# A change to a kernel

A Trainium2 kernel in raw Bass. Each change is traced through the code before it is run; then its result is given, and at the end why.

## The inputs

From the reference program:

~~~python
D_MODEL = 1024
BATCH = 1
SEQ = 512
DEPTH = 2
DEC_BATCH = 8
DEC_SEQ = 8
PAST_LEN = 4096
PAGE_SIZE = 128
N_MIXERS = 2
N_HGRN_LAYERS = (DEPTH + 1) // 2
N_S5_LAYERS = DEPTH // 2
HGRN_HEAD_DIM = 128
HGRN_HEADS = D_MODEL // HGRN_HEAD_DIM
HGRN_CHUNK = 32
S5_GROUP_CH = 16
S5_GROUPS = D_MODEL // S5_GROUP_CH
S5_STATE = 64
S5_DT_MIN = 1e-3
S5_DT_MAX = 1e-1
D_FF = 2816
MACARON_SCALE = 0.5
EPS = 1e-6
GATE_FLOOR = 1e-30
kernel_name = "hgrn2_s5_macaron_hybrid_step"
_drawn_inputs = setup_inputs
def setup_inputs(seed: int = 0) -> dict:
    key = jax.random.key(seed)
    ks = iter(jax.random.split(key, 32))
    f32 = jnp.float32
    def nrm(shape, scale):
        return jax.random.normal(next(ks), shape, f32) * scale
    def gain(shape):
        return 1.0 + nrm(shape, 0.02)
    D, F = D_MODEL, D_FF
    G, GC, P = S5_GROUPS, S5_GROUP_CH, S5_STATE
    H, K = HGRN_HEADS, HGRN_HEAD_DIM
    NA, NB = N_HGRN_LAYERS, N_S5_LAYERS
    return {
        "x_prompt": nrm((BATCH, SEQ, D), 1.0),
        "x_sample": nrm((DEC_BATCH, DEC_SEQ, D), 1.0),
        "state_hgrn": nrm((NA, DEC_BATCH, H, K, K), 0.3),
        "state_s5_re": nrm((NB, DEC_BATCH, G, P), 0.1),
        "state_s5_im": nrm((NB, DEC_BATCH, G, P), 0.1),
        "ln_ffn1": gain((DEPTH, D)),
        "ffn1_w_in": nrm((DEPTH, D, 2 * F), D ** -0.5),
        "ffn1_w_out": nrm((DEPTH, F, D), F ** -0.5),
        "ln_mix": gain((DEPTH, D)),
        "ln_ffn2": gain((DEPTH, D)),
        "ffn2_w_in": nrm((DEPTH, D, 2 * F), D ** -0.5),
        "ffn2_w_out": nrm((DEPTH, F, D), F ** -0.5),
        "hgrn_lb_logits": nrm((DEPTH, D), 0.1),
        "hgrn_w_in": nrm((NA, D, 4 * D), D ** -0.5),
        "hgrn_gnorm": gain((NA, K)),
        "hgrn_w_out": nrm((NA, D, D), D ** -0.5),
        "s5_a_re": -0.5 + nrm((NB, G, P), 0.01),
        "s5_a_im": jnp.pi * jnp.arange(P, dtype=f32) + nrm((NB, G, P), 0.01),
        "s5_log_dt": jax.random.uniform(next(ks), (NB, G), f32, math.log(S5_DT_MIN), math.log(S5_DT_MAX)),
        "s5_b_re": nrm((NB, G, P, GC), (2 * GC) ** -0.5),
        "s5_b_im": nrm((NB, G, P, GC), (2 * GC) ** -0.5),
        "s5_c_re": nrm((NB, G, GC, P), (2 * P) ** -0.5),
        "s5_c_im": nrm((NB, G, GC, P), (2 * P) ** -0.5),
        "s5_d": nrm((NB, D), 1.0),
        "s5_w_glu": nrm((NB, D, 2 * D), D ** -0.5),
        "ln_final": gain((D,)),
    }
def setup_inputs(seed=0):
    import zlib
    import numpy as np
    out = dict(_drawn_inputs(seed))
    spreads = {}
    factors = {'ln_ffn1': 3.681,
     'ln_ffn2': 5.747,
     'hgrn_gnorm': 15.982,
     's5_a_re': 16.727,
     's5_c_re': 24.504,
     's5_c_im': 24.648,
     'ln_final': 7.822}
    for name, (base, spread) in spreads.items():
        noise = np.random.default_rng([zlib.crc32(name.encode()), seed]).standard_normal(out[name].shape)
        drawn = base * np.exp(spread * noise) if base else spread * noise
        out[name] = __import__('jax').numpy.asarray(drawn.astype(out[name].dtype))
    for name, factor in factors.items():
        out[name] = (out[name] * factor).astype(out[name].dtype)
    return out
~~~

## The kernel

This version passes the check below. Parts that the changes do not touch are left out, as marked.

~~~python
from contextlib import ExitStack
import concourse.bass as bass
from concourse import mybir
F32 = mybir.dt.float32
F32R = mybir.dt.float32r
I32 = mybir.dt.int32
U8 = mybir.dt.uint8
ALU = mybir.AluOpType
ACT = mybir.ActivationFunctionType
D_MODEL = 1024
SEQ = 512
DEC_BATCH = 8
# ... lines 13 to 15 left out
GROUPS = 64
GROUP_CH = 16
# ... lines 18 to 20 left out
P = 128
# ... lines 22 to 26 left out
NK = D_MODEL // P
# ... lines 28 to 34 stand in the diff
FORM_OF = (0, 1, 4, 2, 5, 3, 6)
HALVINGS = (1, 2, 4, 8, 16, 32, 64)
LEVELS = 1 + len(HALVINGS)
SAMPLE_LEVELS = 4
LIFT = 8
BLOCKS = T // LIFT
PROMPT_BLOCKS = SEQ // LIFT
ST = GROUPS // 2
ST_CT = ST // NK
# ... lines 44 to 48 left out
        self.kind, self.name, self.pairs, self.kt, self.cols = kind, name, pairs, kt, cols
        self.size = kt * cols * P
        self.pair0, self.tile0 = at["pair"], at["tile"]
# ... lines 52 to 58 left out
def phases():
    at = {"pair": 0, "tile": 0}
    out = []
    def ffn(name):
        f0 = 0
        for g, n in enumerate(FAST_GROUPS if name in FAST else F_GROUPS):
            if name in FAST:
                up = Phase("sup", (name, g), 0, NK, 2, at)
                up.units, up.v0 = n, FAST.index(name) * UNITS + f0
            else:
                up = Phase("up", (name, g), n // 2, NK, 2, at)
# ... lines 70 to 81 left out
class Chain:
    def __init__(self, eng, sem):
        self.eng, self.sem, self.base, self.n = eng, sem, 0, 0
# ... lines 85 to 92 left out
    def settle(self):
        done, self.base, self.n = self.n, self.base + self.n, 0
        return done
def build_trunk(nc, x_prompt, x_sample, state_hgrn, state_s5_re, state_s5_im, ln_ffn1, ffn1_w_in, ffn1_w_out,
# ... lines 97 to 124 left out
    eps_t = sb("eps_t", [P, 1])
    table = sb("table", [P, 1])
# ... lines 127 to 133 left out
    rho8 = sb("rho8", [P, ST])
# ... lines 135 to 207 left out
    TABLE = 4 * ST * PROMPT_BLOCKS
# ... lines 209 to 211 left out
    tab_c = sb("tab_c", [P, ST, PROMPT_BLOCKS], at=table_at)
    tab_s = sb("tab_s", [P, ST, PROMPT_BLOCKS], at=table_at + TABLE)
    tab_r = sb("tab_r", [P, ST, PROMPT_BLOCKS], at=table_at + 2 * TABLE)
    tab_t = sb("tab_t", [P, ST, PROMPT_BLOCKS // 2], at=table_at - TABLE // 2)
# ... lines 216 to 218 left out
    band = sb("band", [P, 2 * P - GROUP_CH], at=band_at)
# ... lines 220 to 277 left out
    def sem(name):
        return ctx.enter_context(nc.semaphore(name))
    with ctx:
# ... lines 281 to 300 left out
        free = [sem(f"free{s}") for s in range(2)]
# ... lines 302 to 372 left out
        band_done = sem("band_done")
# ... lines 374 to 391 left out
        a_ld = [sem(f"a_ld{b}") for b in range(2)]
        b_ld = [sem(f"b_ld{b}") for b in range(2)]
        d_ld = [sem(f"d_ld{b}") for b in range(3)]
        sum1_done = [sem(f"sum1_done{b}") for b in range(2)]
        sum3_done = [sem(f"sum3_done{b}") for b in range(2)]
# ... lines 397 to 399 left out
        prod_done = sem("prod_done")
# ... lines 401 to 406 stand in the diff
        form_ready = sem("form_ready")
        up_at, at = {}, 0
        for p in PH:
            if p.kind == "up":
# ... lines 411 to 415 left out
        x_at, at = {}, 0
        for p in PH:
            if p.fast:
                x_at[p.name] = at
# ... lines 420 to 432 stand in the diff
# ... lines 433 to 444 left out
        def spare_tile(ph, i, j, a):
# ... lines 446 to 451 stand in the diff
            return s_raw6[v % 3][:] if f == 6 else s_raw[v % 2][f // 2][:, f % 2]
# ... lines 453 to 483 left out
        def level_halves(ap, n):
            half = HALVINGS[n - 1]
# ... lines 486 to 492 left out
        def _(sp):
# ... lines 494 to 521 left out
            def load_pair(ph, i):
                for j in range(2):
# ... lines 524 to 533 left out
                    else:
                        for r in range(2):
                            k0, k1 = r * ph.kt // 2, (r + 1) * ph.kt // 2
# ... lines 537 to 552 stand in the diff
                        for s in range(2):
                            sp.wait_ge(full[s], glu_ph.tile0 + 2 * glu_ph.pairs - 1)
                near = first or after_glu
# ... lines 556 to 559 left out
                sp.dma_start(raw_of(v, 0), w[0][:, :, 0, f, :]).then_inc(a_ld[v % 2], 16)
                if v >= 3:
                    sp.wait_ge(prod_done, 7 * (v - 3) + 7)
# ... lines 563 to 574 stand in the diff
                sp.dma_start(raw_of(v, 4), w[0][:, :, 1, f, :]).then_inc(b_ld[v % 2], 16)
# ... lines 576 to 589 left out
            def spread_taps(ct):
                for t in range(LIFT):
                    at = (LIFT - 1 - t) * GROUP_CH
                    src = kz_d[ct, :, :, at:at + P].rearrange("g c q -> c g q")
                    sp.dma_start(wi_d[ct, t * GROUP_CH:(t + 1) * GROUP_CH], src).then_inc(wi_st_done, 16)
# ... lines 595 to 614 left out
            for ph in PH:
# ... lines 616 to 630 left out
                elif makes_s5:
                    for i in range(ph.pairs):
# ... lines 633 to 639 stand in the diff
                            sp.wait_ge(ssq_done, 3 * NK + 1)
# ... lines 641 to 646 left out
                elif ph.kind == "glu":
# ... lines 648 to 667 left out
                    for r, s in enumerate((re_s, im_s)):
                        v = s[0].rearrange("b g p -> b (g p)").rearrange("b (s q) -> (b s) q", q=P)
# ... lines 670 to 677 stand in the diff
                        if v < 6:
                            spread_taps(v - 2)
                        elif 8 <= v < 12:
                            spread_taps(v - 4)
# ... lines 682 to 688 stand in the diff
                        load_pair(ph, i)
                elif ph.kind == "hgrn_out":
# ... lines 691 to 694 left out
                    load_unit(0)
                    load_unit(1)
# ... lines 697 to 717 left out
        def _(pool):
            nc.gpsimd.memset(ident[:], 0.0).then_inc(begun, 1)
            nc.gpsimd.memset(ones[:], 1.0).then_inc(consts, 1)
            nc.gpsimd.memset(eps_t[:], EPS).then_inc(consts, 1)
# ... lines 722 to 731 left out
                                    pattern=[[-DEC_SEQ, DEC_BATCH]], channel_multiplier=1).then_inc(consts, 1)
# ... lines 733 to 742 stand in the diff
            act.dma_start(x_rows[:, 0:CHUNKS, 0:w], x_v[:, :, 0:w]).then_inc(x_in, 16)
            act.dma_start(x_rows[0:SAMPLE, CHUNKS, :], x_sample.rearrange("b t d -> (b t) d")).then_inc(x_in, 16)
            lam_rows = s5_a_re[0].rearrange("g p -> (g p)").rearrange("(s q) -> s q", q=P)
            act.dma_start(lam_in[0:ST, :], lam_rows).then_inc(lam_ld, 16)
            lam_rows = s5_a_im[0].rearrange("g p -> (g p)").rearrange("(s q) -> s q", q=P)
            act.dma_start(lam_in[ST:2 * ST, :], lam_rows).then_inc(lam_ld, 16)
            act.dma_start(dt_in[2 * ST:3 * ST, :], s5_log_dt[0].rearrange("(s g) -> s g", g=2)).then_inc(lam_ld, 16)
            def split(ph, j, i, prev, i_prev, k0=0):
                if prev is not None:
# ... lines 752 to 754 left out
                    elif prev.kind == "glu":
                        for s in range(2):
                            act.wait_ge(full[s], i_prev * 2 + (prev.tile0 + j + 1))
                    elif prev.cols == 2:
                        act.wait_ge(full[1], i_prev * 2 + (prev.tile0 + j + 1))
                    else:
                        act.wait_ge(full[j], i_prev + (prev.tile0 + 1))
# ... lines 762 to 778 left out
            def norm_tile(r, m, taken):
                gain, fill = NORMS[r]
                act.wait_ge(*taken)
                if r:
                    act.wait_ge(ssq_done, m + (r - 1) * NK)
                act.wait_ge(begun, 1)
                if fill is not None:
                    nc.scalar.activation(cols(h_hi, m), cols(x, m), ACT.Copy, scale=vec[:, bass.ds(m + gain, 1)])\
                        .then_inc(h_hi_done, 1)
                if r:
                    nc.scalar.activation(sq[:], cols(x, m), ACT.Square).then_inc(sq_done, 1)
                if r == len(NORMS) - 1:
# ... lines 791 to 808 stand in the diff
                nc.scalar.activation(hi_group(g), raw_group(v, g), ACT.Copy).then_inc(s_hi_done, 1)
            def form_tile(r, m, taken):
                q, (p, odd) = FORMED.index(r), divmod(m, 2)
                gain = vec[:, NORMS[r][0] + m:NORMS[r][0] + m + 1]
                act.wait_ge(*taken)
                act.wait_ge(ssq_done, m + (r - 1) * NK)
                if odd:
# ... lines 816 to 820 left out
                    nc.scalar.activation(r_odd[:, 0:2], halves(cols(x, m)), ACT.Copy, scale=gain).then_inc(raw_done, 1)
# ... lines 822 to 827 left out
                if not odd:
                    act.wait_ge(form_done, 16 * q + 4 * p + 1)
                    nc.scalar.activation(hf_hi[:, p, 0:2], r_even[:, 0:2], ACT.Copy).then_inc(form_hi_done, 1)
                elif p < KP - 1:
                    act.wait_ge(form_done, 16 * q + 4 * p + 4)
                    nc.scalar.activation(hf_hi[:, p, 2:7], r_odd[:], ACT.Copy).then_inc(form_hi_done, 1)
                else:
                    act.wait_ge(form_done, 16 * q + 4 * p + 2)
                    nc.scalar.activation(hf_hi[:, p, 2:5], r_odd[:, 0:3], ACT.Copy).then_inc(form_hi_done, 1)
                    act.wait_ge(form_done, 16 * q + 4 * p + 4)
                    nc.scalar.activation(hf_hi[:, p, 5:7], r_odd[:, 3:5], ACT.Copy).then_inc(form_hi_done, 1)
            def sup(n, ph):
                base, down_ph, was = up_at[ph.name], PH[n + 1], PH[n - 1]
                def gate_high(vl):
                    act.wait_ge(g_full, base + vl + 1)
                    nc.scalar.activation(cols(fg_hi, vl), ft_g[:], ACT.Copy).then_inc(g_hi_done, 1)
                for vl in range(ph.units):
# ... lines 845 to 849 left out
                    else:
                        act.wait_ge(form_done, 16 * (v // UNITS + 1))
                    nc.scalar.activation(fau[:, 0:HALF], bank_of(v, 0), ACT.Copy).then_inc(snap_done, 1)
# ... lines 853 to 857 left out
                    nc.scalar.activation(fe[:], bank_of(v, 2), ACT.Copy).then_inc(snap_done, 1)
# ... lines 859 to 950 left out
                def unit(i, j, last=False):
                    u = i * 2 + (base + j)
                    t = i * 2 + (ph.tile0 + j)
                    piece = ct0 is not None and not last
                    if ct0 is None or j or isinstance(i, int) and i == 0:
                        split_next(n, ph, j, i, last)
                    if piece and j == 0:
                        c_piece(i + ct0)
                    if ph is PH[0] and j == 0 and isinstance(i, int) and i == 0:
                        take_rstd()
                    elif ph.name[1] == 0 and j == 0 and isinstance(i, int) and i == 0:
                        root(READS[(ph.kind, ph.name)])
                    act.wait_ge(free[0], t + 1)
                    act.wait_ge(g_full, u)
                    nc.scalar.activation(t_s[:], t_a[:], ACT.Silu).then_inc(silu_done, 1)
                    act.wait_ge(g_full, u + 1)
                    act.wait_ge(begun, 1)
                    nc.scalar.activation(cols(g_hi, i * 2 + j), t_g[:], ACT.Copy).then_inc(g_hi_done, 1)
                    if piece and j == 1:
                        split(ph, 1, i + 1, ph, i)
                        store_c(i + ct0)
                        store_b_and_taps(i + ct0)
# ... lines 973 to 979 left out
            def lift(i, j):
                m = i * 2 + j
                if not isinstance(i, int) or i:
                    act.wait_ge(u_st[j], i * 16)
                nc.scalar.activation(u_in[j][:], lifted(cols(x, m)), ACT.Copy,
                                     scale=vec[:, bass.ds(m + NORMS[4][0], 1)]).then_inc(u_in_done, 1)
                act.wait_ge(u_in_done, m + 1)
                act.wait_ge(begun, 1)
                act.dma_start(u_d[m], u_in[j][:]).then_inc(u_st[j], 16)
            def ffn_down(n, ph):
                r = MAKES.get((ph.kind, ph.name))
                ct0 = PIECES.get((ph.kind, ph.name))
                def unit(i, j, last=False):
                    at_once = ph.kind == "hgrn_out" and isinstance(i, int) and i == 0
                    if at_once and j == 0:
                        split(ph, 0, 1, ph, 0, OUT_EARLY)
                    if not at_once:
                        split_next(n, ph, j, i, last)
                    if ct0 is not None:
                        if j == 0:
                            c_piece(i + ct0)
                        else:
                            store_c(i + ct0)
                    split_ahead(n, ph, j, last)
                    taken = (free[j], i + (ph.tile0 + 1))
                    if r in FORMED:
                        m = i * 2 + j
                        if m in (3, 5):
                            unit_high(0, m - 3)
                            unit_high(0, m - 2)
                        form_tile(r, m, taken)
                    elif r is not None:
                        norm_tile(r, i * 2 + j, taken)
                    if r == 4:
                        lift(i, j)
                    if r == 4 and last and j == 0:
                        nc.scalar.activation(table[:], eps_t[:], ACT.Sqrt)
                    if ct0 is not None and j == 1:
                        store_b_and_taps(i + ct0)
# ... lines 1019 to 1030 left out
            def fast_down(n, ph):
                r = MAKES.get((ph.kind, ph.name))
                for m in range(NK):
                    i, j = divmod(m, 2)
                    if m + 2 < NK:
# ... lines 1036 to 1043 stand in the diff
                    nc.scalar.activation(k_t[b][:], pre[:], ACT.Sigmoid, scale=-1.0).then_inc(sig_done, 1)
# ... lines 1045 to 1047 left out
                def project_g(n, b):
                    act.wait_ge(free[1], n * 2 + (ph.tile0 + 2))
                    nc.scalar.activation(s_g[b][:], pre[:], ACT.Silu).then_inc(silu_g, 1)
                def take_turned(m, bank_done, dst, done):
# ... lines 1052 to 1055 left out
                    nc.scalar.activation(dst[:].rearrange("p c q -> p (c q)"), turned_both, ACT.Copy).then_inc(done, 1)
# ... lines 1057 to 1064 left out
                def hold(m, b, n):
# ... lines 1066 to 1068 left out
                    nc.scalar.activation(level_halves(k_at(b, n + 1), n)[:, :, 1], level_halves(k_at(b, n), n)[:, :, 1],
                                         ACT.Copy).then_inc(held_done, 1)
# ... lines 1071 to 1150 left out
            def s5(n, ph):
# ... lines 1152 to 1176 left out
                def z_high(ct):
                    act.wait_ge(t3_full, ct + 1)
                    nc.scalar.activation(halves(z_hi[:, ct]), turned_back(ct), ACT.Copy).then_inc(z_hi_done, 1)
# ... lines 1180 to 1190 left out
                nc.scalar.activation(table[:], eps_t[:], ACT.Sigmoid)
                act.wait_ge(f_full, 1)
                nc.scalar.activation(fp_rows[:].rearrange("p r q -> p (r q)"), ps[0:ST, 4, 0:2 * P], ACT.Copy)\
                    .then_inc(f_done, 1)
                act.wait_ge(f_full, 2)
                nc.scalar.activation(fs_rows[:].rearrange("p r h q -> p (r h q)"), ps[:, 5, :], ACT.Copy)\
                    .then_inc(f_done, 1)
                def unit(i, j, last=False):
                    if not (isinstance(i, int) and i == 0 and j == 0):
# ... lines 1200 to 1212 stand in the diff
                    for j in range(2):
                        unit(i, j, last=i == ph.pairs - 1)
            for n, ph in enumerate(PH):
                if ph.fast:
                    fast_down(n, ph)
                else:
                    {"sup": sup, "up": ffn_up, "down": ffn_down, "hgrn_in": hgrn, "hgrn_out": ffn_down,
                     "glu": s5}[ph.kind](n, ph)
            act.wait_ge(rms_full, 1)
            nc.scalar.activation(y_rs[:, 0:CHUNKS], ps[:, 4, 0:CHUNKS], ACT.Sqrt, scale=1.0 / D_MODEL, bias=eps_t[:])
            nc.scalar.activation(y_rs[0:SAMPLE, CHUNKS:CHUNKS + 1], ps[0:SAMPLE, 4, CHUNKS:CHUNKS + 1], ACT.Sqrt,
                                 scale=1.0 / D_MODEL, bias=eps_t[0:SAMPLE]).then_inc(rms_root, 1)
# ... lines 1225 to 1231 left out
        def _(dve):
            link = Chain(dve, dve_link)
            V = nc.vector
            def norm_tile(r, m):
                gain, fill = NORMS[r]
                if fill is not None:
                    dve.wait_ge(h_hi_done, m + (fill * NK + 1))
                    V.scalar_tensor_tensor(out=cols(h_lo, m), in0=cols(x, m), scalar=vec[:, bass.ds(m + gain, 1)],
                                           in1=f32(cols(h_hi, m)), op0=ALU.mult, op1=ALU.subtract).then_inc(h_ready, 1)
                if r:
                    dve.wait_ge(ssq_done, m + (r - 1) * NK)
                    dve.wait_ge(sq_done, m + ((r - 1) * NK + 1))
                    V.tensor_tensor(ssq[:], ssq[:], sq[:], ALU.add).then_inc(ssq_done, 1)
# ... lines 1245 to 1249 left out
            def rest_next(n, ph, j, i, last):
# ... lines 1251 to 1255 left out
                elif n + 1 < len(PH) and not into_sup(n):
# ... lines 1257 to 1261 left out
            def form_rest(q, p, f0, f1, count):
                dve.wait_ge(form_hi_done, N_FORM * q + count)
                src = r_even[:, f0:f1] if f0 < 2 else r_odd[:, f0 - 2:f1 - 2]
# ... lines 1265 to 1271 stand in the diff
                if not odd:
                    V.tensor_tensor(r_even[:, 1], r_even[:, 0], r_even[:, 2], ALU.subtract).then_inc(form_done, 1)
                    add_square(r, m)
                    form_rest(q, p, 0, 2, 2 * p + 1)
                    return
                dve.wait_ge(form_done, 16 * q + 4 * p + 1)
                V.scalar_tensor_tensor(out=r_odd[:, 2], in0=r_even[:, 1], scalar=-1.0, in1=r_odd[:, 1], op0=ALU.mult,
                                       op1=ALU.subtract).then_inc(form_done, 1)
                V.tensor_tensor(r_odd[:, 3], r_odd[:, 1], r_even[:, 2], ALU.subtract).then_inc(form_done, 1)
                dve.wait_ge(form_done, 16 * q + 4 * p + 2)
                V.scalar_tensor_tensor(out=r_odd[:, 4], in0=r_odd[:, 2], scalar=-1.0, in1=r_odd[:, 0], op0=ALU.mult,
                                       op1=ALU.subtract).then_inc(form_done, 1)
                if p < KP - 1:
                    add_square(r, m)
                    form_rest(q, p, 2, 7, 2 * p + 2)
                else:
                    form_rest(q, p, 2, 5, 2 * p + 2)
# ... lines 1289 to 1310 stand in the diff
                V.tensor_tensor(lo_group(v, g), raw_group(v, g), f32(hi_group(g)), ALU.subtract).then_inc(s_lo_done, 1)
            def sup(n, ph):
# ... lines 1313 to 1331 left out
                def normalised(v):
# ... lines 1333 to 1342 stand in the diff
                    upper_sum(v)
                    reciprocal(FORMED[v // UNITS])
                    normalised(v)
                    unit_rest(v + 1, 2)
                    unit_rest(v + 1, 3)
                for vl in range(ph.units):
# ... lines 1349 to 1371 left out
                        rest(down_ph, 1, 0)
# ... lines 1373 to 1384 stand in the diff
                    V.scalar_tensor_tensor(out=halves(cols(x, m)), in0=pair(j), scalar=-0.5, in1=halves(cols(x, m)),
                                           op0=ALU.mult, op1=ALU.add).then_inc(free[j], 1)
                    if m + 2 < NK:
# ... lines 1388 to 1395 stand in the diff
                dve.wait_ge(ssq_zero, r)
# ... lines 1397 to 1428 left out
            V.tensor_copy(lam_in[2 * ST:3 * ST].rearrange("s (g p) -> s g p", g=2),
                          dt_in[2 * ST:3 * ST].unsqueeze(2).to_broadcast([ST, 2, STATE])).then_inc(dt_done, 1)
# ... lines 1431 to 1573 left out
            def rotation_start():
                for b in range(2):
                    dve.wait_ge(s_st[b], 32 * HEADS // 2 + 1)
                link(V.tensor_copy(tab_c[:, :, 0], rot8[:, 0]))
                link(V.tensor_copy(tab_s[:, :, 0], rot8[:, 1]))
            def rotation_double(n, parts=(0, 1)):
                a_c, a_s = tab_c[:, :, 0:n], tab_s[:, :, 0:n]
                b_c, b_s = (t[:, :, n - 1:n].to_broadcast([P, ST, n]) for t in (tab_c, tab_s))
                o_c, o_s, t = tab_c[:, :, n:2 * n], tab_s[:, :, n:2 * n], tab_t[:, :, 0:n]
                if 0 in parts:
                    link(V.tensor_tensor(o_c, a_c, b_c, ALU.mult))
                    link(V.tensor_tensor(t, a_s, b_s, ALU.mult))
                    link(V.tensor_tensor(o_c, o_c, t, ALU.subtract))
                if 1 in parts:
# ... lines 1588 to 1605 stand in the diff
                link(V.tensor_tensor(t2, a_i, b_i, ALU.mult))
# ... lines 1607 to 1645 left out
            def ffn_up(n, ph):
# ... lines 1647 to 1650 left out
                def unit(i, j, last=False):
                    u = i * 2 + (base + j)
                    t = i * 2 + (ph.tile0 + j)
                    rest_next(n, ph, j, i, last)
                    if ct0 is not None and not last:
                        if j == 0:
                            b_part(i + ct0)
                        else:
                            c_part(i + ct0)
                    dve.wait_ge(full[0], t + 1)
                    scaled(t_a[:], SPARE if spare_tile(ph, i, j, 0) else 0).then_inc(free[0], 1)
                    dve.wait_ge(full[1], t + 1)
                    scaled(t_b[:], 1).then_inc(free[1], 1)
                    dve.wait_ge(g_ready, u)
                    dve.wait_ge(free[1], t + 1)
                    dve.wait_ge(silu_done, u + 1)
                    V.tensor_tensor(t_g[:], t_b[:], t_s[:], ALU.mult).then_inc(g_full, 1)
                    dve.wait_ge(g_hi_done, u + 1)
                    V.tensor_tensor(cols(g_lo, i * 2 + j), t_g[:], f32(cols(g_hi, i * 2 + j)), ALU.subtract)\
                        .then_inc(g_ready, 1)
                first = 0
                if ph is PH[0]:
# ... lines 1673 to 1689 left out
                    long_powers()
# ... lines 1691 to 1718 stand in the diff
                    for j in range(2):
# ... lines 1720 to 1722 left out
                    first = 1
                if first < ph.pairs - 1:
                    with dve.Fori(first, ph.pairs - 1) as i:
# ... lines 1726 to 1735 left out
            def down(n, ph):
# ... lines 1737 to 1739 left out
                if r is not None:
# ... lines 1741 to 1749 stand in the diff
                    if at_once and j == 0:
# ... lines 1751 to 1753 left out
                    if pieces and j == 0:
                        b_part(i + ct0)
# ... lines 1756 to 1770 stand in the diff
                    if r in FORMED:
                        form_tile(r, m)
                    elif r is not None:
                        norm_tile(r, m)
                link.settle()
# ... lines 1776 to 1801 left out
            def hgrn(n_ph, ph):
# ... lines 1803 to 1807 left out
                def update(m, b, n):
                    if n == 0:
                        dve.wait_ge(gates_done, m + 1)
                        dve.wait_ge(free[0], m * 2 + (ph.tile0 + 1))
# ... lines 1812 to 1815 left out
                    half = HALVINGS[n - 1]
# ... lines 1817 to 1988 left out
            def s5(n, ph):
                link.settle()
                crossed = sq[:, 0:2 * ST * DEC_BATCH].rearrange("p (r s b) -> p r s b", r=2, b=DEC_BATCH)
                def sampled_decay():
                    by = [lam8[:, q].unsqueeze(3).to_broadcast([P, 2, ST, DEC_BATCH]) for q in range(2)]
# ... lines 1994 to 1996 left out
# ... lines 1997 to 2002 stand in the diff
                def scale_lifted(ct):
                    dve.wait_ge(u_ld[ct], 16 * LIFT)
                    u = u_lift[:, G_CT * ct:G_CT * (ct + 1), :]
                    V.tensor_tensor(u, u, rs8[:].unsqueeze(1).to_broadcast([P, G_CT, BLOCKS]), ALU.mult).then_inc(u_done, 1)
# ... lines 2007 to 2010 left out
                def states(ct):
# ... lines 2012 to 2022 left out
                    def sampled_states():
                        V.tensor_tensor(s5_fs[:, :, :, tiles].rearrange("p r b s -> p r s b"),
                                        v[:, :, :, PROMPT_BLOCKS:], sampled[:, :, tiles], ALU.add).then_inc(v_read, 1)
# ... lines 2026 to 2063 left out
                link.settle()
                clear_ssq(5)
                def unit(i, j, last=False):
                    t = i * 2 + (ph.tile0 + j)
                    m = i * 2 + j
# ... lines 2069 to 2079 stand in the diff
                    dve.wait_ge(free[0], t + 1)
                    x_m = cols(x, m).rearrange("p (n t) -> p n t", t=LIFT)
                    V.tensor_tensor(x_m, x_m, placed(rstd[:]), ALU.add).then_inc(gs_done, 1)
                    form_tile(5, m)
# ... lines 2084 to 2101 left out
        def _(pe):
# ... lines 2103 to 2192 left out
            def ffn_up(ph):
                first = reads_norm(ph) if (ph.kind, ph.name) in READS else None
# ... lines 2195 to 2282 left out
            def down(ph):
# ... lines 2284 to 2316 left out
            def hgrn(ph):
# ... lines 2318 to 2393 left out
                def step(n, b, m, last=False):
                    first = reads_norm(ph) if isinstance(n, int) and n == 0 else None
# ... lines 2396 to 2440 left out
            def s5(ph):
# ... lines 2442 to 2592 left out
~~~

## The check

Each version is built for the chip and then run in the instruction-level simulator with its race detector on. The run must end, and the outputs must be finite and agree with the reference within bounds. A version can fail by a data race, a semaphore race, a deadlock, NaN or inf, wrong values, a read of memory that it has not written, or a refusal by the build. The simulator fills memory that was never written with NaN and refuses most reads of bytes that still belong to an earlier tile.

## Change 1, to the kernel above

~~~diff
--- before.py
+++ after.py
@@ -28,7 +28,8 @@
 CHUNKS = SEQ // P
 F_GROUPS = (12, 10)
 FAST_GROUPS = (6, 8, 8)
-FAST = ("ffn2_0", "ffn2_1")
+FAST = ("ffn2_0", "ffn1_1", "ffn2_1")
+LATE = 2
 UNITS = sum(FAST_GROUPS)
 KP = 4
 FORMS = 7
@@ -401,6 +402,8 @@
         snap_done = sem("snap_done")
         post_done = sem("post_done")
         down_scaled = sem("down_scaled")
+        pool_sums = [sem(f"pool_sums{b}") for b in range(2)]
+        decay_table_done = sem("decay_table_done")
         raw_done = sem("raw_done")
         form_done = sem("form_done")
         form_hi_done = sem("form_hi_done")
@@ -420,13 +423,14 @@
                 at += NK
         COL = {"ln_ffn1": 0, "ln_mix": 16, "ln_ffn2": 32, "ln_final": 48, "lb": 56, "s5_d": 72, "gnorm": 80}
         NVEC = 81
-        NORMS = [(COL["ln_ffn1"], 0), (COL["ln_mix"], 1), (COL["ln_ffn2"], None), (COL["ln_ffn1"] + NK, 2),
+        NORMS = [(COL["ln_ffn1"], 0), (COL["ln_mix"], 1), (COL["ln_ffn2"], None), (COL["ln_ffn1"] + NK, None),
                  (COL["ln_mix"] + NK, None), (COL["ln_ffn2"] + NK, None), (COL["ln_final"], None)]
         MAKES = {("down", ("ffn1_0", 1)): 1, ("hgrn_out", ("hgrn", 0)): 2, ("down", ("ffn2_0", 2)): 3,
-                 ("down", ("ffn1_1", 1)): 4, ("glu", ("s5", 0)): 5, ("down", ("ffn2_1", 2)): 6}
-        FORMED = (2, 5)
+                 ("down", ("ffn1_1", 2)): 4, ("glu", ("s5", 0)): 5, ("down", ("ffn2_1", 2)): 6}
+        FORMED = (2, 3, 5)
+        V_LATE = LATE * UNITS
         PIECES = {("down", ("ffn1_0", 0)): 0, ("up", ("ffn1_0", 1)): NK // 2}
-        READS = {("up", ("ffn1_0", 0)): 0, ("hgrn_in", ("hgrn", 0)): 1, ("up", ("ffn1_1", 0)): 3}
+        READS = {("up", ("ffn1_0", 0)): 0, ("hgrn_in", ("hgrn", 0)): 1}
         Y_BANK = [6, 0, 2, 4, 6]
         SPARE = 3
         BROADCAST = 5
@@ -446,6 +450,9 @@
             return (ph.kind, ph.name) in READS and isinstance(i, int) and i == 0 and (j, a) == (1, 0)
         hgrn_ph = next(p for p in PH if p.kind == "hgrn_in")
         glu_ph = next(p for p in PH if p.kind == "glu")
+        POOLED = (UNITS, UNITS + 1)
+        def n_sum(v):
+            return v // 2 + 1 - sum(p <= v and p % 2 == v % 2 for p in POOLED)
         N_FORM = 2 * KP + 1
         BANKS = ((0, 6, 7), (3, 1, 2))
         def raw_of(v, f):
@@ -537,16 +544,16 @@
                             sp.dma_start(dst[:, 0, k0:k1], src[0][:, k0:k1]).then_inc(w_dma[j], 16)
             def load_unit(v):
                 q, f = divmod(v, UNITS)
-                w = ffn2_w_in[q].rearrange("(k two p) (a f c) -> two p k a f c", two=2, p=P, a=2, c=P)
+                w = (ffn2_w_in[0], ffn1_w_in[1], ffn2_w_in[1])[q].rearrange("(k two p) (a f c) -> two p k a f c", two=2, p=P, a=2, c=P)
                 first = q == 0 and v < 2
-                after_glu = q == 1 and v < UNITS + 2
+                after_glu = q == LATE and v < V_LATE + 2
                 if first:
                     sp.wait_ge(full[1], hgrn_ph.tile0 + 2 * hgrn_ph.pairs)
                     sp.wait_ge(o_full, HEADS)
                 if after_glu:
                     sp.wait_ge(z_ready, NK)
                     sp.wait_ge(f_done, 2)
-                    if v == UNITS:
+                    if v == V_LATE:
                         for j in range(2):
                             sp.wait_ge(w_ready[j], glu_ph.pair0 + glu_ph.pairs)
                     else:
@@ -563,12 +570,12 @@
                 sp.dma_start(raw_of(v, 6), w[1][:, :, 1, f, :]).then_inc(d_ld[v % 3], 16)
                 freed(1)
                 sp.dma_start(raw_of(v, 1), w[0][:, :, 1, f, :]).then_inc(a_ld[v % 2], 16)
-                if v == UNITS + 1:
+                if v == V_LATE + 1:
                     for s in range(2):
                         sp.wait_ge(full[s], glu_ph.tile0 + 2 * glu_ph.pairs)
                 freed(3)
                 sp.dma_start(raw_of(v, 3), w[1][:, :, 0, f, :]).then_inc(b_ld[v % 2], 16)
-                if v == UNITS:
+                if v == V_LATE:
                     for s in range(2):
                         sp.wait_ge(full[s], glu_ph.tile0 + 2 * glu_ph.pairs - 1)
                 freed(4)
@@ -633,7 +640,7 @@
                         load_pair(ph, i)
                         if i < NK // 2:
                             load_piece(i + PIECES[(ph.kind, ph.name)])
-                elif ph.kind == "down" and ph.name == ("ffn1_1", 1):
+                elif ph.kind == "down" and ph.name == ("ffn1_1", 2):
                     for i in range(ph.pairs):
                         load_pair(ph, i)
                         if i == 1:
@@ -670,8 +677,8 @@
                         sp.dma_start(v.rearrange("(h r) q -> r h q", h=2), fs_rows[:, r]).then_inc(f_st, 16)
                     with sp.Fori(1, ph.pairs) as i:
                         load_pair(ph, i)
-                    load_unit(UNITS)
-                    load_unit(UNITS + 1)
+                    load_unit(V_LATE)
+                    load_unit(V_LATE + 1)
                 elif ph.kind == "sup":
                     for v in range(ph.v0 + 2, ph.v0 + ph.units):
                         load_unit(v)
@@ -682,7 +689,7 @@
                 elif ph.fast:
                     load_pair(ph, 0)
                     n_up = ph.f0 + ph.kt
-                    if n_up < UNITS:
+                    if n_up < UNITS or ph.name[0] == "ffn2_0":
                         for v in range(2):
                             load_unit(FAST.index(ph.name[0]) * UNITS + n_up + v)
                     with sp.Fori(1, ph.pairs) as i:
@@ -733,10 +740,12 @@
             pool.wait_ge(consts, 7)
             nc.gpsimd.affine_select(out=own_seq[:], in_=own_seq[:], compare_op=ALU.is_ge, fill=0.0, base=DEC_SEQ - 1,
                                     pattern=[[DEC_SEQ, DEC_BATCH]], channel_multiplier=-1).then_inc(consts, 1)
-            for v in range(2 * UNITS):
+            for v in POOLED:
                 pool.wait_ge(a_ld[v % 2], 32 * (v // 2 + 1))
                 pool.wait_ge(d_ld[v % 3], 16 * (v // 3 + 1))
-                nc.gpsimd.dma_start(raw_of(v, 1), raw_of(v, 6), accum_op=ALU.add).then_inc(sum1_done[v % 2], 16)
+                nc.gpsimd.dma_start(raw_of(v, 1), raw_of(v, 6), accum_op=ALU.add).then_inc(pool_sums[v % 2], 16)
+                pool.wait_ge(b_ld[v % 2], 32 * (v // 2 + 1))
+                nc.gpsimd.dma_start(raw_of(v, 4), raw_of(v, 0), accum_op=ALU.add).then_inc(pool_sums[v % 2], 16)
         @block.scalar
         def _(act):
             x_v, w = x_prompt[0].rearrange("(c p) d -> p c d", p=P), D_MODEL // 2
@@ -791,18 +800,21 @@
                     nc.scalar.activation(cols(y_n, m), cols(x, m), ACT.Copy, scale=vec[:, bass.ds(m + gain, 1)])\
                         .then_inc(yn_done, 1)
             def unit_high(v, g):
-                if v % UNITS:
+                if v:
                     act.wait_ge(prod_done, 7 * (v - 1) + (2, 4, 6, 7)[g])
-                elif v == 0 and g == 0:
+                elif g == 0:
                     for b in range(2):
                         act.wait_ge(s_st[b], 32 * HEADS // 2 + 1)
-                if g == 0:
-                    act.wait_ge(sum1_done[v % 2], 16 * (v // 2 + 1))
+                if v in POOLED:
+                    act.wait_ge(pool_sums[v % 2], 32)
+                elif g == 0:
+                    act.wait_ge(sum1_done[v % 2], n_sum(v))
                 if g == 1:
                     act.wait_ge(b_ld[v % 2], 32 * (v // 2 + 1))
                     act.wait_ge(sums_done, 2 * v + 1)
                 if g == 2:
-                    act.wait_ge(sum3_done[v % 2], v // 2 + 1)
+                    if v not in POOLED:
+                        act.wait_ge(sum3_done[v % 2], n_sum(v))
                     act.wait_ge(sums_done, 2 * v + 2)
                 if g == 3:
                     act.wait_ge(d_ld[v % 3], 16 * (v // 3 + 1))
@@ -1036,8 +1048,21 @@
                         split(ph, j, i + 1, ph, i)
                     elif m + 2 == NK and n + 1 < len(PH) and not into_sup(n):
                         split(PH[n + 1], 0, 0, ph, None)
-                    if r is not None:
-                        norm_tile(r, m, (free[j], i + (ph.tile0 + 1)))
+                    taken = (free[j], i + (ph.tile0 + 1))
+                    if r in FORMED:
+                        if m in (3, 5):
+                            unit_high(FORMED.index(r) * UNITS, m - 3)
+                            unit_high(FORMED.index(r) * UNITS, m - 2)
+                        form_tile(r, m, taken)
+                    elif r is not None:
+                        norm_tile(r, m, taken)
+                    if r == 4:
+                        lift(i, j)
+                        if m == 1:
+                            later = rho8[:].unsqueeze(2).to_broadcast([P, ST, PROMPT_BLOCKS - 1])
+                            nc.scalar.activation(tab_r[:, :, 1:], later, ACT.Copy).then_inc(decay_table_done, 1)
+                        if m == NK - 2:
+                            nc.scalar.activation(table[:], eps_t[:], ACT.Sqrt)
             def hgrn(n_ph, ph):
                 def project_f(n, b):
                     act.wait_ge(free[1], n * 2 + (ph.tile0 + 1))
@@ -1200,13 +1225,13 @@
                         split_next(n, ph, j, i, last)
                     t = i * 2 + (ph.tile0 + j)
                     if last and j == 1:
-                        unit_high(UNITS, 0)
+                        unit_high(V_LATE, 0)
                     act.wait_ge(full[1], t + 1)
                     act.wait_ge(gs_done, i * 2 + j)
                     nc.scalar.activation(halves(rstd[:]), pair(1), ACT.Sigmoid).then_inc(free[1], 1)
                     if last and j == 1:
                         for g in range(1, 4):
-                            unit_high(UNITS, g)
+                            unit_high(V_LATE, g)
                     split_ahead(n, ph, j, last)
                     form_tile(5, i * 2 + j, (gs_done, i * 2 + (j + 1)))
                 for i in range(ph.pairs):
@@ -1265,7 +1290,7 @@
                 V.tensor_tensor(hf_lo[:, p, f0:f1], src, f32(hf_hi[:, p, f0:f1]), ALU.subtract).then_inc(form_ready, 1)
             def form_tile(r, m):
                 q, (p, odd) = FORMED.index(r), divmod(m, 2)
-                if m == 0 and q == 1:
+                if m == 0 and q == LATE:
                     dve.wait_ge(f_done, 2)
                     dve.wait_ge(f_st, 64)
                 dve.wait_ge(raw_done, NK * q + m + 1)
@@ -1289,22 +1314,27 @@
                     add_square(r, m)
                     form_rest(q, p, 5, 7, 2 * p + 3)
             def sum_three(v):
-                dve.wait_ge(a_ld[v % 2], 32 * (v // 2 + 1))
-                dve.wait_ge(b_ld[v % 2], 32 * (v // 2 + 1))
-                V.tensor_tensor(raw_of(v, 4), raw_of(v, 4), raw_of(v, 0), ALU.add).then_inc(sum3_done[v % 2], 1)
-                if v % UNITS >= 2:
+                if v in POOLED:
+                    dve.wait_ge(pool_sums[v % 2], 32)
+                else:
+                    dve.wait_ge(a_ld[v % 2], 32 * (v // 2 + 1))
+                    dve.wait_ge(d_ld[v % 3], 16 * (v // 3 + 1))
+                    V.tensor_tensor(raw_of(v, 1), raw_of(v, 1), raw_of(v, 6), ALU.add).then_inc(sum1_done[v % 2], 1)
+                    dve.wait_ge(b_ld[v % 2], 32 * (v // 2 + 1))
+                    V.tensor_tensor(raw_of(v, 4), raw_of(v, 4), raw_of(v, 0), ALU.add).then_inc(sum3_done[v % 2], 1)
+                    dve.wait_ge(sum1_done[v % 2], n_sum(v))
+                if v >= 2:
                     dve.wait_ge(prod_done, 7 * (v - 2) + 3)
-                dve.wait_ge(sum1_done[v % 2], 16 * (v // 2 + 1))
                 V.tensor_tensor(raw_of(v, 2), raw_of(v, 1), raw_of(v, 0), ALU.add).then_inc(sums_done, 1)
             def sum_fourth(v):
                 dve.wait_ge(b_ld[v % 2], 32 * (v // 2 + 1))
                 dve.wait_ge(sums_done, 2 * v + 1)
-                if v % UNITS >= 2:
+                if v >= 2:
                     dve.wait_ge(prod_done, 7 * (v - 2) + 6)
                 V.tensor_tensor(raw_of(v, 5), raw_of(v, 2), raw_of(v, 3), ALU.add).then_inc(sums_done, 1)
             def unit_rest(v, g):
-                if g == 0:
-                    dve.wait_ge(sum3_done[v % 2], v // 2 + 1)
+                if g == 0 and v not in POOLED:
+                    dve.wait_ge(sum3_done[v % 2], n_sum(v))
                 if g < 2:
                     dve.wait_ge(sums_done, 2 * v + g + 1)
                 dve.wait_ge(s_hi_done, 4 * v + g + 1)
@@ -1333,10 +1363,10 @@
                     dve.wait_ge(post_done, 3 * v + 2)
                     V.tensor_tensor(fca[:], fca[:], rstd[:], ALU.mult).then_inc(post_done, 1)
                 def first_unit(v):
-                    if v:
+                    if v == V_LATE:
                         sum_three(v + 1)
                     unit_rest(v + 1, 0)
-                    if v:
+                    if v == V_LATE:
                         sum_fourth(v + 1)
                     lower_sum(v)
                     unit_rest(v + 1, 1)
@@ -1373,12 +1403,45 @@
                     if nxt is not None:
                         unit_rest(nxt, 2)
                         unit_rest(nxt, 3)
+            def ahead(v, m):
+                if m == 2:
+                    sum_three(v)
+                    sum_fourth(v)
+                elif m in (4, 6):
+                    unit_rest(v, m - 4)
+                    unit_rest(v, m - 3)
+                elif m == NK - 1:
+                    sum_three(v + 1)
+                    sum_fourth(v + 1)
+            def tables(m):
+                if m == 0:
+                    link(V.memset(band[:], 0.0))
+                    V.memset(band[:, P - GROUP_CH:P], 1.0).then_inc(band_done, 1)
+                    V.memset(tab_r[:, :, 0:1], 0.0)
+                    rotation_start()
+                    rotation_double(1)
+                elif m == 1:
+                    rotation_double(2)
+                    rotation_double(4)
+                elif m == 2:
+                    rotation_double(8)
+                elif m == 3:
+                    rotation_length()
+                elif m == 4:
+                    rotation_double(16)
+                elif m == 5:
+                    rotation_double(32, (0,))
+                elif m == 6:
+                    rotation_double(32, (1,))
             def fast_down(n, ph):
                 r = MAKES.get((ph.kind, ph.name))
+                link.settle()
                 if r is not None:
                     clear_ssq(r)
                 for m in range(NK):
                     i, j = divmod(m, 2)
+                    if r in FORMED:
+                        ahead(FORMED.index(r) * UNITS, m)
                     dve.wait_ge(full[j], i + (ph.tile0 + 1))
                     V.tensor_tensor(pair(j), pair(j), halves(rstd[:]), ALU.mult).then_inc(down_scaled, 1)
                     dve.wait_ge(down_scaled, x_at[ph.name] + m + 1)
@@ -1388,8 +1451,12 @@
                         rest(ph, j, i + 1)
                     elif m + 2 == NK and n + 1 < len(PH) and not into_sup(n):
                         rest(PH[n + 1], 0, 0)
-                    if r is not None:
+                    if r in FORMED:
+                        form_tile(r, m)
+                    elif r is not None:
                         norm_tile(r, m)
+                    if r == 4:
+                        tables(m)
             def clear_ssq(r):
                 dve.wait_ge(norm_full, r)
                 V.memset(ssq[:], 0.0).then_inc(ssq_zero, 1)
@@ -1588,18 +1655,15 @@
                     link(V.tensor_tensor(o_s, a_c, b_s, ALU.mult))
                     link(V.tensor_tensor(t, a_s, b_c, ALU.mult))
                     link(V.tensor_tensor(o_s, o_s, t, ALU.add))
-            def rotation_length(half):
-                at = slice(half * PROMPT_BLOCKS // 2, (half + 1) * PROMPT_BLOCKS // 2)
-                c, s, r, t = tab_c[:, :, at], tab_s[:, :, at], tab_r[:, :, at], tab_t[:]
+            def rotation_length():
+                n = PROMPT_BLOCKS // 4
+                c, s, r, t = tab_c[:, :, 0:n], tab_s[:, :, 0:n], tab_t[:, :, 0:n], tab_t[:, :, n:2 * n]
                 link(V.tensor_tensor(r, c, c, ALU.mult))
                 link(V.tensor_tensor(t, s, s, ALU.mult))
                 link(V.tensor_tensor(r, r, t, ALU.add))
                 link(V.tensor_scalar(r, r, -0.5, 1.5, ALU.mult, ALU.add))
                 link(V.tensor_tensor(c, c, r, ALU.mult))
                 link(V.tensor_tensor(s, s, r, ALU.mult))
-            def decay_table():
-                link(V.memset(tab_r[:, :, 0:1], 0.0))
-                link(V.tensor_copy(tab_r[:, :, 1:], rho8[:].unsqueeze(2).to_broadcast([P, ST, PROMPT_BLOCKS - 1])))
             def complex_mult(out_r, out_i, a, b, t1, t2, done, negate_i=False):
                 (a_r, a_i), (b_r, b_i) = a, b
                 link(V.tensor_tensor(t1, a_r, b_r, ALU.mult))
@@ -1691,28 +1755,6 @@
                     unit(4, 1)
                     level_masks(3, len(HALVINGS))
                     first = 5
-                if ph.name == ("ffn1_1", 0):
-                    unit(0, 0)
-                    unit(0, 1)
-                    rotation_start()
-                    for n_known in (1, 2, 4):
-                        rotation_double(n_known)
-                    unit(1, 0)
-                    rotation_double(8)
-                    unit(1, 1)
-                    rotation_double(16)
-                    unit(2, 0)
-                    rotation_double(32, (0,))
-                    unit(2, 1)
-                    rotation_double(32, (1,))
-                    unit(3, 0)
-                    rotation_length(0)
-                    unit(3, 1)
-                    rotation_length(1)
-                    unit(4, 0)
-                    decay_table()
-                    unit(4, 1)
-                    first = 5
                 link.settle()
                 at, per = link.base, PIECE_LINKS if ct0 is not None else 0
                 if not first:
@@ -1741,9 +1783,6 @@
                     if ph.kind == "hgrn_out":
                         dve.wait_ge(o_ready, HEADS)
                     clear_ssq(r)
-                if r == 4:
-                    link(V.memset(band[:], 0.0))
-                    V.memset(band[:, P - GROUP_CH:P], 1.0).then_inc(band_done, 1)
                 scale = 1.0 if ph.kind == "hgrn_out" else 0.5
                 def unit(i, j, last=False):
                     at_once = ph.kind == "hgrn_out" and isinstance(i, int) and i == 0
@@ -1756,15 +1795,7 @@
                         c_part(i + ct0)
                     m = i * 2 + j
                     if r in FORMED:
-                        if m == 2:
-                            sum_three(0)
-                            sum_fourth(0)
-                        elif m in (4, 6):
-                            unit_rest(0, m - 4)
-                            unit_rest(0, m - 3)
-                        elif m == NK - 1:
-                            sum_three(1)
-                            sum_fourth(1)
+                        ahead(0, m)
                     dve.wait_ge(full[j], i + (ph.tile0 + 1))
                     V.scalar_tensor_tensor(out=halves(cols(x, m)), in0=pair(j), scalar=scale,
                                            in1=halves(cols(x, m)), op0=ALU.mult, op1=ALU.add).then_inc(free[j], 1)
@@ -1997,6 +2028,7 @@
                     link(V.tensor_tensor(sampled, sampled, crossed, ALU.add))
                     link.settle()
                 dve.wait_ge(ssq_done, 4 * NK)
+                dve.wait_ge(decay_table_done, 1)
                 dve.wait_ge(sd_done, 5)
                 V.reciprocal(rs8[:], rs8[:]).then_inc(rstd_done, 1)
                 dve.wait_ge(rstd_done, 4)
@@ -2069,11 +2101,11 @@
                     if not (isinstance(i, int) and i == 0 and j == 0):
                         rest_next(n, ph, j, i, last)
                     if m == NK - 1:
-                        sum_three(UNITS)
-                        unit_rest(UNITS, 0)
-                        sum_fourth(UNITS)
+                        sum_three(V_LATE)
+                        unit_rest(V_LATE, 0)
+                        sum_fourth(V_LATE)
                         for g in range(1, 4):
-                            unit_rest(UNITS, g)
+                            unit_rest(V_LATE, g)
                     dve.wait_ge(full[0], t + 1)
                     dve.wait_ge(free[1], t + 1)
                     V.tensor_tensor(halves(rstd[:]), pair(0), halves(rstd[:]), ALU.mult).then_inc(free[0], 1)
~~~

### Trace

1. Hunks in order.
 - `FAST` gains "ffn1_1" in the middle; `LATE = 2`. Units become 66 (UNITS = 6+8+8 = 22).
 - New semaphores `pool_sums[2]`, `decay_table_done`.
 - `NORMS[3]` loses its fill; `MAKES` key for r=4 becomes group 2; `FORMED = (2, 3, 5)`; `V_LATE = 44`; `READS` loses r=3.
 - `POOLED = (22, 23)`, `n_sum`.
 - SP `load_unit`: three weight sources, late conditions at 44 and 45; `ffn1_1` down branch key; the last `ffn2_0` down loads units 22 and 23.
 - Pool: accumulating DMAs only for 22 and 23, two each.
 - ACT `unit_high` waits; `fast_down` gains forms, lift, the `tab_r` fill and the Sqrt preload; s5 uses V_LATE.
 - DVE: `form_tile` at LATE, `sum_three`, `sum_fourth`, `unit_rest`, `first_unit`, new `ahead` and `tables`, `fast_down`, `rotation_length`; tables leave `ffn_up`, the band leaves `down`; s5 waits `decay_table_done`.

2. Unit numbering and loads. `load_unit(FAST.index(ph.name[0]) * UNITS + n_up + v)` for the last `ffn2_0` down has n_up = 14+8 = 22 and gives units 22 and 23. For the last `ffn1_1` down the key `("ffn1_1", 2)` takes the earlier branch, so no extra units load there; 44 and 45 load in the glu branch. Sup groups load `ph.v0 + 2` onward: group 0 of `ffn1_1` has v0 = 22, hence 24 to 27, then its down loads 28 and 29. Every unit 0 to 65 is loaded once. The source tuple is indexed 0, 1, 2 for v 21, 22, 44: `ffn2_w_in[0]`, `ffn1_w_in[1]`, `ffn2_w_in[1]`. That agrees with FAST.

3. Do the sum counts fit? `n_sum(v) = v//2 + 1 - ...`. v=0: 1. v=20: 11. v=24: 13-1 = 12; the DVE increments on parity 0 before it are 0..20 (11), so unit 24 is the 12th. v=65: 33-1 = 32; odd units 1..65 are 33, less unit 23. The counts match on both parities, for sum1 and sum3 alike.

4. Do the two Pool DMAs on one semaphore expose a partial count? Each adds 16 to `pool_sums[v % 2]`, and 22 and 23 use different members. All printed waits are for 32, the full total, which no intermediate mixture reaches. The Trainium skill's DMA page warns only about waits below the sum of those in flight. Pool waits a_ld 32*12 = 384 and d_ld[1] 16*8 = 128 for v=22, then b_ld 384. The operands are distinct (1 += 6, 4 += 0), and accumulation issued from GpSimd is the form that page requires. Closed by `pool_sums[v % 2], 32`.

5. Non-pooled sums on DVE. raw1 += raw6 after a_ld and d_ld; raw4 += raw0 after b_ld; then `dve.wait_ge(sum1_done[v % 2], n_sum(v))` before raw2 = raw1 + raw0. The same-engine read-after-write has its semaphore. ACT g=0 reads forms 0 and 1 after sum1; g=2 after sum3 and sums 2v+2. `unit_rest` waits sum3 at g=0. `sum_three(v)` overwrites raw2 of v-2 after product 7*(v-2)+3. For v=22 that is 143, already reached when the down begins on PE. The blocks are ordered.

6. Could `ahead` deadlock in the last `ffn2_0` down (r=3, q=1)? DVE at m=2 waits only for loads and Pool. SP issues `load_pair(ph, 0)`, then units 22 and 23, then later pairs; the printed release wait `7 * (v - 3) + 7` is 140 and 147, from units 19 and 20, finished before the down. ACT at m=3 calls `unit_high(22, 0)` and (22, 1), which need prod_done 7*21+2 and +4 and the sums from DVE m=2. DVE at m=4 then waits `s_hi_done` 4*22+2 = 90, which ACT gave at m=3 before its own form 3. At m=6, 4*22+4 = 92 comes from ACT m=5. At m=7 DVE makes sums for 23. No cycle appears. `first_unit(22)` then skips the sums for 23, because `ahead` already made them; only v=44 makes 45 there.

7. Form counters. ACT and DVE use q = 1: raw_done 8+m+1, form_done base 16, form_hi base 9. The consumer waits `16 * (v // UNITS + 1)`: 32 at v=22. The f_rows guard moves to q == LATE; it had to, since f_done is only raised in s5, after r=3. `reciprocal(FORMED[v // UNITS])` gives r=3 at v=22.

8. rstd order. Dropping r=3 from READS removes one root and reciprocal; FORMED adds one for r=3. The number of norms read before s5 is unchanged, so `dve.wait_ge(rstd_done, 4)` sees the same order. The fill of NORMS[3] was the last one (2), so no later h_hi count shifts.

9. fast_down for r=4. The order per tile is `free[j]`, norm_tile, then tables on DVE; ACT waits `taken`, writes Square, then `lift`. `u_in[j]` reuse waits `u_st[j], i*16`. The ACT split for the next phase keeps the form that fast_down already used. Does the glu need something that ffn_down's `split_ahead` did? Its body is left out. s5 `unit` skips split_next at (0,0) on ACT and rest_next on DVE alike, and DVE `down` prints no ahead twin; the printed lines show no missing tile.

10. tab_r. DVE: `V.memset(tab_r[:, :, 0:1], 0.0)` at m=0, with no increment of its own, then linked rotations. ACT writes columns 1 to 63 at m=1 after free[1], which DVE raises only in tile 1. The bytes are disjoint anyway. The reader waits `decay_table_done, 1`, and column 0 lies on DVE well before later linked instructions. rho8 was written early by DVE, and ACT has since waited on later DVE increments.

11. Tables. Doubling 1, 2, 4, 8 fills 16 columns; `rotation_length` normalises `0:16` with scratch tab_t 0:16 and 16:32, inside its 32 columns; 16 and 32 then fill 64. A length correction carried out at 16 leaves only two more doublings of rounding, so values stay near unit length. link.settle() at the head of fast_down resets the chain count; s5 settles again.

12. Overlap of memory. Do table writes at m=0..6 or band hit live bytes, now that the down reads `fg_hi` and fg_lo? The s_st wait sits on DVE in rotation_start and on ACT in unit_high(0,0). PE products of unit 43 precede the first full[j] of the down, so raw, hi and lo unit buffers are idle. Placement against fg lies in omitted layout lines, as does the target of the SP load after `ssq_done, 3 * NK + 1`. No printed line shows an overlap.

13. s5 uses V_LATE everywhere UNITS stood: unit_high(44, 0) waits prod_done 7*43+2, long met; DVE sum_three(44) waits a_ld 32*23, sum1 n_sum = 22. SP's near loads for 44 and 45 keep their glu waits.

14. Weighing: counters, bank handoffs and load order all close. The riskiest new access is ACT's fill of `tab_r` beside DVE, closed by `dve.wait_ge(decay_table_done, 1)` and free[1]; the residual risk is the unprinted overlap of tables with the fast down's operands. The forecast is a pass.

Verdict before the run: it passes the check (chance of passing: 70 in 100).

### Result

The version passed the check.

## Why change 1 passed

A near version failed with a semaphore race:

~~~text
SemaphoreRace: DVE (I-8516) waits for semaphore $246 pool_sums >= 32, which can be met by Pool (I-1978) (incremented it to 16), Pool (I-1980) (incremented it to 32) and also by Pool (I-1983) (incremented it to 48), Pool (I-1985) (incremented it to 64): on hardware the wait may pass after either.
~~~

From that version to this one:

~~~diff
--- before.py
+++ after.py
@@ -403,5 +403,5 @@
         post_done = sem("post_done")
         down_scaled = sem("down_scaled")
-        pool_sums = sem("pool_sums")
+        pool_sums = [sem(f"pool_sums{b}") for b in range(2)]
         decay_table_done = sem("decay_table_done")
         raw_done = sem("raw_done")
@@ -744,7 +744,7 @@
                 pool.wait_ge(a_ld[v % 2], 32 * (v // 2 + 1))
                 pool.wait_ge(d_ld[v % 3], 16 * (v // 3 + 1))
-                nc.gpsimd.dma_start(raw_of(v, 1), raw_of(v, 6), accum_op=ALU.add).then_inc(pool_sums, 16)
+                nc.gpsimd.dma_start(raw_of(v, 1), raw_of(v, 6), accum_op=ALU.add).then_inc(pool_sums[v % 2], 16)
                 pool.wait_ge(b_ld[v % 2], 32 * (v // 2 + 1))
-                nc.gpsimd.dma_start(raw_of(v, 4), raw_of(v, 0), accum_op=ALU.add).then_inc(pool_sums, 16)
+                nc.gpsimd.dma_start(raw_of(v, 4), raw_of(v, 0), accum_op=ALU.add).then_inc(pool_sums[v % 2], 16)
         @block.scalar
         def _(act):
@@ -807,5 +807,5 @@
                         act.wait_ge(s_st[b], 32 * HEADS // 2 + 1)
                 if v in POOLED:
-                    act.wait_ge(pool_sums, 32 * (POOLED.index(v) + 1))
+                    act.wait_ge(pool_sums[v % 2], 32)
                 elif g == 0:
                     act.wait_ge(sum1_done[v % 2], n_sum(v))
@@ -1316,5 +1316,5 @@
             def sum_three(v):
                 if v in POOLED:
-                    dve.wait_ge(pool_sums, 32 * (POOLED.index(v) + 1))
+                    dve.wait_ge(pool_sums[v % 2], 32)
                 else:
                     dve.wait_ge(a_ld[v % 2], 32 * (v // 2 + 1))
~~~

The easiest break was the completion count of the Pool accumulating DMAs for `POOLED = (UNITS, UNITS + 1)`, units 22 and 23. Pool waits for each unit's loads but never for the preceding sums to land, so all four DMAs can be in flight together.

In the near version all four raised one `pool_sums`, and `sum_three` waited for `32 * (POOLED.index(v) + 1)`. The message names a DVE wait for 32 that the increments to 16 and 32 can meet, and also those to 48 and 64. The wait is unit 22's, since unit 23's asks for 64, and by Pool's program order the later pair is unit 23's. Partial completions of unit 23's DMAs could fill unit 22's count while its own bytes were still arriving.

The passing version uses `.then_inc(pool_sums[v % 2], 16)` and waits `pool_sums[v % 2], 32`. Units 22 and 23 get members 0 and 1. Each member receives exactly 16 + 16, so 32 means both sums of that unit have landed, in either order.

The rule is in the message, and the Trainium skill's DMA page agrees: DMAs in flight that share a semaphore can satisfy a wait early. The page measured stale data from this on trn2; the near version on a chip is not run.

The trace in hindsight. Step 4 decided it: separate members for 22 and 23, and a wait for the full 32. Step 14 named the `tab_r` fill as riskiest, whereas the near failure was in `pool_sums`.

Step 4 is false in "warns only about waits below the sum of those in flight". The DMA page also asks for one semaphore per in-flight slot, and warns of accumulating DMAs beside other accesses of the same bytes. Here the total of 32 and the distinct destinations `raw_of(v, 1)` and `raw_of(v, 4)` cover both.

Step 6 is false in "DVE at m=2 waits only for loads and Pool": `sum_three(22)` and `sum_fourth(22)` also wait `prod_done` 143 and 146, which are products of unit 20, so its conclusion of no cycle stands.

Steps 8, 9 and 12 rested on left-out lines: the roots and reciprocals, the split helpers, and the layout. The pass settles the doubts of steps 9 and 12 for the simulator.

To carry over. When several accumulating DMAs that may be in flight together signal completion, check that every increment of the semaphore that a wait does not count is ordered after that wait or after the increments that it counts; otherwise give each unit its own semaphore.
